# A change to a kernel

A Trainium2 kernel in Tile. Each change is traced through the code before it is run; then its result is given, and at the end why.

## The inputs

From the reference program:

~~~python
D_MODEL = 1024
BATCH = 1
SEQ = 256
DEPTH = 2
N_HEADS = 8
KV_HEADS = 2
GROUP = N_HEADS // KV_HEADS
HEAD_DIM = 64
Q_DIM = N_HEADS * HEAD_DIM
KV_DIM = KV_HEADS * HEAD_DIM
WINDOW = 128
BLOCK = 128
NUM_BUCKETS = 32
MAX_DISTANCE = 128
CONV_DIM = 512
CONV_WIDTH = 31
N_BRANCHES = 2
GATE_DIM = N_BRANCHES * D_MODEL
IN_DIM = Q_DIM + 2 * KV_DIM + 2 * CONV_DIM + GATE_DIM
D_FF = 2816
PLE_DIM = 256
NEG_INF = -1e9
kernel_name = "hybrid_gated_swa_conformer_encoder"
_drawn_inputs = setup_inputs
def setup_inputs(seed: int = 0) -> dict:
    key = jax.random.key(seed)
    ks = jax.random.split(key, 26)
    f32 = jnp.float32
    def w(k, shape, fan_in):
        return jax.random.normal(k, shape, f32) * (fan_in ** -0.5)
    def gain(k, shape):
        return 1.0 + 0.02 * jax.random.normal(k, shape, f32)
    L, D = DEPTH, D_MODEL
    return {
        "x": jax.random.normal(ks[0], (BATCH, SEQ, D), f32),
        "p": jax.random.normal(ks[1], (DEPTH, BATCH, SEQ, PLE_DIM), f32),
        "rel_bias": 0.1 * jax.random.normal(ks[2], (NUM_BUCKETS, N_HEADS), f32),
        "norm_ffn1": gain(ks[3], (L, D)),
        "w_ffn1_in": w(ks[4], (L, D, 2 * D_FF), D),
        "w_ffn1_out": w(ks[5], (L, D_FF, D), D_FF),
        "norm_mix": gain(ks[6], (L, D)),
        "w_in": w(ks[7], (L, D, IN_DIM), D),
        "q_norm": gain(ks[8], (L, HEAD_DIM)),
        "k_norm": gain(ks[9], (L, HEAD_DIM)),
        "sink": 0.5 * jax.random.normal(ks[10], (L, N_HEADS), f32),
        "conv_w": w(ks[11], (L, CONV_WIDTH, CONV_DIM), CONV_WIDTH),
        "conv_b": 0.02 * jax.random.normal(ks[12], (L, CONV_DIM), f32),
        "conv_ln_g": gain(ks[13], (L, CONV_DIM)),
        "conv_ln_b": 0.02 * jax.random.normal(ks[14], (L, CONV_DIM), f32),
        "w_attn_out": w(ks[15], (L, Q_DIM, D), Q_DIM),
        "w_conv_out": w(ks[16], (L, CONV_DIM, D), CONV_DIM),
        "w_o": w(ks[17], (L, D, D), D),
        "norm_ffn2": gain(ks[18], (L, D)),
        "w_ffn2_in": w(ks[19], (L, D, 2 * D_FF), D),
        "w_ffn2_out": w(ks[20], (L, D_FF, D), D_FF),
        "norm_pe": gain(ks[21], (L, D)),
        "w_pe_gate": w(ks[22], (L, D, D), D),
        "w_pe_proj": w(ks[23], (L, PLE_DIM, D), PLE_DIM),
    }
def setup_inputs(seed=0):
    import zlib
    import numpy as np
    out = dict(_drawn_inputs(seed))
    spreads = {}
    factors = {'rel_bias': 8.0,
     'norm_ffn1': 5.686,
     'norm_mix': 6.101,
     'q_norm': 8.0,
     'k_norm': 8.0,
     'sink': 8.0,
     'conv_b': 14.215,
     'conv_ln_g': 18.909,
     'conv_ln_b': 24.563,
     'norm_ffn2': 6.232,
     'norm_pe': 64.0}
    for name, (base, spread) in spreads.items():
        noise = np.random.default_rng([zlib.crc32(name.encode()), seed]).standard_normal(out[name].shape)
        drawn = base * np.exp(spread * noise) if base else spread * noise
        out[name] = __import__('jax').numpy.asarray(drawn.astype(out[name].dtype))
    for name, factor in factors.items():
        out[name] = (out[name] * factor).astype(out[name].dtype)
    return out
~~~

## The kernel

This version passes the check below. Parts that the changes do not touch are left out, as marked.

~~~python
import math
from contextlib import ExitStack
import concourse.bass as bass
import concourse.tile as tile
from concourse import mybir
from concourse.masks import make_identity
from concourse._compat import with_exitstack
F32 = mybir.dt.float32
F32R = mybir.dt.float32r
AF = mybir.ActivationFunctionType
ALU = mybir.AluOpType
AX = mybir.AxisListType
P = 128
T = 256
D = 1024
KD = D // P
L = 2
FF = 2816
KF = FF // P
HD = 64
QD = 512
CD = 512
KC = CD // P
TAPS = 31
PAD = TAPS // 2
GROUP = 4
NH = 8
PLE = 256
NREL = 512
NEG = -1e9
LOOK = 6
RAW_BUFS = 4
BACKGROUND = 800
WEIGHTS_LAG = 100
ATTN = 7
W_BUFS = 7
ROW = 64
G0, G1, G2 = 24, 16, 8
PLACE = 4
class Weights:
    def __init__(self, tc, raw_pool, w_pool):
        self.tc, self.nc = tc, tc.nc
        self.raw_pool, self.w_pool = raw_pool, w_pool
        self.units, self.specs = [], []
        self.raw, self.ready, self.held, self.hooks = {}, {}, {}, []
        self.next_load = self.next_prep = self.next_get = 0
        self.rest, self.pin, self.lag = 0, None, 0
    def unit(self, k, n, sources):
        self.units.append((k, n, sources))
        return len(self.units) - 1
    def spec(self, k, n, pieces):
        self.specs.append((k, n, pieces, False))
    def raw_spec(self, unit, k, c0, n):
        self.specs.append((k, n, [(unit, 0, c0, 0, n)], True))
    def limit(self):
        held = [p[0] for s in self.specs[self.next_get : self.next_prep] if s[3] for p in s[2]]
        return min(held) + RAW_BUFS - 1 if held else len(self.units) - 1
    def load_upto(self, u):
        while self.next_load <= min(u, self.limit(), len(self.units) - 1):
            k, n, sources = self.units[self.next_load]
            t = self.raw_pool.tile([P, KD * 256], F32, name="raw", tag="raw")
            v = t[:, : k * n].rearrange("p (k n) -> p k n", n=n)
            for place, src in sources:
                self.nc.sync.dma_start(place(v), src)
            self.raw[self.next_load] = v
            self.next_load += 1
    def prep_upto(self, i):
        nc = self.nc
        while self.next_prep <= min(i, len(self.specs) - 1):
            k, n, pieces, as_is = self.specs[self.next_prep]
            for u, *_ in pieces:
                self.load_upto(u + RAW_BUFS - 2)
                if u >= self.next_load:
                    return
            if as_is:
                ((u, k0, s0, _, w),) = pieces
                self.ready[self.next_prep] = self.raw[u][:, k0 : k0 + k, s0 : s0 + w]
                self.next_prep += 1
                continue
            hi = self.w_pool.tile([P, KD * P], F32R, name="w_hi")
            lo = self.w_pool.tile([P, KD * P], F32R, name="w_lo")
            hv = hi[:, : k * n].rearrange("p (k n) -> p k n", n=n)
            lv = lo[:, : k * n].rearrange("p (k n) -> p k n", n=n)
            for u, k0, s0, d0, w in pieces:
                src = self.raw[u][:, k0 : k0 + k, s0 : s0 + w]
                parts = (
                    nc.scalar.copy(out=hv[:, :, d0 : d0 + w], in_=src),
                    nc.vector.tensor_tensor(
                        out=lv[:, :, d0 : d0 + w],
                        in0=src,
                        in1=hv[:, :, d0 : d0 + w].bitcast(F32),
                        op=ALU.subtract,
                    ),
                )
                if self.pin:
                    for ins in parts:
                        self.pin(ins)
                    self.pin = None
            self.ready[self.next_prep] = (hv, lv)
            self.next_prep += 1
    def later(self, n, fn):
        self.hooks.append((self.next_get + n - 1, fn))
    def finish(self):
        for _, fn in self.hooks:
            fn()
        self.hooks = []
    def get(self):
        i = self.next_get
        due = [fn for at, fn in self.hooks if at <= i]
        self.hooks = [h for h in self.hooks if h[0] > i]
        for fn in due:
            fn()
        p0 = self.tc.cur_priority
        self.tc.cur_priority = p0 + self.lag
        self.prep_upto(i + LOOK - self.rest)
        self.tc.cur_priority = p0
        self.next_get += 1
        return self.ready.pop(i)
@with_exitstack
def encoder_kernel(ctx: ExitStack, tc: tile.TileContext, a: dict, out: bass.AP):
    nc = tc.nc
    PS = bass.MemoryType.PSUM
    const = ctx.enter_context(tc.tile_pool(name="const", bufs=1))
    raw_pool = ctx.enter_context(tc.tile_pool(name="raw_pool", bufs=RAW_BUFS))
    w_pool = ctx.enter_context(tc.tile_pool(name="w_pool", bufs=W_BUFS))
    gap0 = ctx.enter_context(tc.tile_pool(name="gap0", bufs=1))
    xp = ctx.enter_context(tc.tile_pool(name="xp", bufs=1))
    tmp = ctx.enter_context(tc.tile_pool(name="tmp", bufs=2))
    gap1 = ctx.enter_context(tc.tile_pool(name="gap1", bufs=1))
    edge = const.tile([P, 24], F32, name="edge")
    nc.gpsimd.memset(edge, 0.0)
    for gap, n in ((gap0, G0), (gap1, G1)):
        nc.gpsimd.memset(gap.tile([P, n], F32, name="gap"), 0.0)
    dram = ctx.enter_context(tc.tile_pool(name="dram", bufs=1, space=bass.MemoryType.DRAM))
    mmp = ctx.enter_context(tc.tile_pool(name="mmp", bufs=4, space=PS))
    atp = ctx.enter_context(tc.tile_pool(name="atp", bufs=2, space=PS))
    def mm_tile(name):
        return mmp.tile([P, 512], F32, name=name, tag="mm")
    def at_tile(name):
        return atp.tile([P, 1024], F32, name=name, tag="at")
    ident = const.tile([P, P], F32, name="ident")
    make_identity(nc, ident)
    x_ld = raw_pool.tile([P, 2, D], F32, name="x_ld", tag="raw")
    xv = a["x"][0].rearrange("(t p) d -> p t d", p=P)
    for i in range(4):
        s = slice(i * 256, (i + 1) * 256)
        nc.sync.dma_start(x_ld[:, :, s], xv[:, :, s])
    col = {}
    par = const.tile([P, 96], F32, name="par")
    def load_params(tile_, rows, load):
        r0 = 0
        for name in rows:
            if name in ("q_norm", "k_norm"):
                for hf in range(2):
                    load(tile_[r0 : r0 + L, hf * HD : (hf + 1) * HD], a[name])
                r0 += L
                continue
            n = a[name].shape[1] // P
            load(tile_[r0 : r0 + L * n, :], a[name].rearrange("l (k p) -> (l k) p", p=P))
            r0 += L * n
    def place_params(tile_, rows, c0):
        r0 = 0
        for name in rows:
            n = 1 if name in ("q_norm", "k_norm") else a[name].shape[1] // P
            col[name] = (c0 + r0, n)
            r0 += L * n
        ps = at_tile("ps_par")
        nc.tensor.transpose(ps[:, :r0], tile_[:r0, :], ident[:r0, :r0])
        nc.scalar.copy(out=par[:, c0 : c0 + r0], in_=ps[:, :r0])
        return c0 + r0
    rows_first = const.tile([L * KD, P], F32, name="rows_first")
    load_params(rows_first, ("norm_ffn1",), nc.scalar.dma_start)
    ws = Weights(tc, raw_pool, w_pool)
    def whole(v):
        return v
    def cols_unit(w, k, c0, n):
        return ws.unit(k, n, [(whole, w[: k * P, c0 : c0 + n].rearrange("(k p) n -> p k n", p=P))])
    def ffn_specs(w_in, w_out, quick=False):
        for j in range(KF // 2):
            if quick and j == 0:
                for c in range(2):
                    for c0 in (0, FF):
                        u = cols_unit(w_in, KD, c0 + c * P, P)
                        ws.spec(KD, P, [(u, 0, 0, 0, P)])
                continue
            ug = cols_unit(w_in, KD, j * 256, 256)
            uu = cols_unit(w_in, KD, FF + j * 256, 256)
            for c in range(2):
                ws.spec(KD, P, [(ug, 0, c * P, 0, P)])
                ws.spec(KD, P, [(uu, 0, c * P, 0, P)])
        for f in range(KD // 2):
            us = [
                ws.unit(n, 256, [(whole, w_out[k0 * P : (k0 + n) * P, f * 256 : (f + 1) * 256].rearrange("(k p) n -> p k n", p=P))])
                for k0, n in KGROUPS
            ]
            for c in range(2):
                for u, (_, n) in zip(us, KGROUPS):
                    ws.spec(n, P, [(u, 0, c * P, 0, P)])
    KGROUPS = [(0, 8), (8, 7), (15, 7)]
    def mix_specs(l):
        w = a["w_in"][l]
        c0 = QD + 2 * P
        def conv_specs(j, n):
            uv = cols_unit(w, KD, c0 + j * P, n * P)
            ug = cols_unit(w, KD, c0 + CD + j * P, n * P)
            for c in range(n):
                ws.spec(KD, P, [(uv, 0, c * P, 0, P)])
                ws.spec(KD, P, [(ug, 0, c * P, 0, P)])
        conv_specs(0, 2)
        ukv = cols_unit(w, KD, QD, 256)
        for i in range(2):
            ws.spec(KC, 256, [(ukv, i * KC, 0, 0, 256)])
        for i in range(2):
            uq = cols_unit(w[i * KC * P : (i + 1) * KC * P], KC, 0, QD)
            for k in range(0, KC, 2):
                ws.spec(2, QD, [(uq, k, 0, 0, QD)])
        conv_specs(2, 2)
        g0 = QD + 2 * P + 2 * CD
        for j in range(8):
            u = cols_unit(w, KD, g0 + j * 256, 256)
            for c in range(2):
                ws.spec(KD, P, [(u, 0, c * P, 0, P)])
        w = a["w_attn_out"][l]
        for j in range(2):
            src = w[:, j * 512 : (j + 1) * 512].rearrange("(v c p) n -> v p c n", v=2, p=HD)
            u = ws.unit(KC, 512, [
                (lambda v: v[0:HD], src[0]),
                (lambda v: v[HD : 2 * HD], src[1]),
            ])
            for c in range(2):
                ws.raw_spec(u, KC, c * 256, 256)
        w = a["w_conv_out"][l]
        for j in range(2):
            u = cols_unit(w, KC, j * 512, 512)
            for c in range(2):
                ws.raw_spec(u, KC, c * 256, 256)
        w = a["w_o"][l]
        for j in range(4):
            u = cols_unit(w, KD, j * 256, 256)
            for c in range(2):
                ws.spec(KD, P, [(u, 0, c * P, 0, P)])
    def pe_specs(l):
        up = cols_unit(a["w_pe_proj"][l], 2, 0, 1024)
        for c in range(2):
            ws.spec(2, 512, [(up, 0, c * 512, 0, 512)])
        for j in range(4):
            u = cols_unit(a["w_pe_gate"][l], KD, j * 256, 256)
            for c in range(2):
                ws.spec(KD, P, [(u, 0, c * P, 0, P)])
    for l in range(L):
        ffn_specs(a["w_ffn1_in"][l], a["w_ffn1_out"][l], quick=l == 0)
        mix_specs(l)
        ffn_specs(a["w_ffn2_in"][l], a["w_ffn2_out"][l])
        pe_specs(l)
    ones_d = const.tile([P, P], F32, name="ones_d")
    nc.gpsimd.memset(ones_d, 1.0 / D)
    eps6 = const.tile([P, 1], F32, name="eps6")
    nc.gpsimd.memset(eps6, 1e-6)
    eps5 = const.tile([P, 1], F32, name="eps5")
    nc.gpsimd.memset(eps5, 1e-5)
    def pcol(name, l, k):
        c0, n = col[name]
        return par[:, c0 + l * n + k : c0 + l * n + k + 1]
    def mm3(ps, w, x, first=True, last=True, k0=0, x_k0=0, n_k=None, cols=slice(0, P)):
        (wh, wl), (xh, xl) = w, x
        n_k = wh.shape[1] if n_k is None else n_k
        for k in range(n_k):
            kx = x_k0 + k
            f, e = first and k == 0, last and k == n_k - 1
            nc.tensor.matmul(ps, wh[:, k0 + k, cols], xh[:, kx, :], start=f, stop=False)
            nc.tensor.matmul(ps, wh[:, k0 + k, cols], xl[:, kx, :], start=False, stop=False)
            nc.tensor.matmul(ps, wl[:, k0 + k, cols], xh[:, kx, :], start=False, stop=e)
    def pair(name, x, fresh):
        if not fresh:
            ps = mm_tile(name).rearrange("p (c t) -> p c t", c=2)
            return ps, [lambda c=c: mm3(ps[:, c, :], ws.get(), x) for c in range(2)]
        ps = at_tile(name).rearrange("p (c t) -> p c t", c=2)[:, :, :T]
        w = []
        def start(c):
            w.append(ws.get())
            mm3(ps[:, c, :], w[c], x, last=False, n_k=KD - 1)
        def end():
            start(1)
            for c in range(2):
                mm3(ps[:, c, :], w[c], x, first=False, k0=KD - 1, x_k0=KD - 1, n_k=1)
        return ps, [lambda: start(0), end]
    x32 = xp.tile([P, KD, T], F32, name="x32", tag="x32")
    def rows(pool, k, name, **kw):
        t = pool.tile([P, k * T + ROW], F32R, name=name, **kw)
        return t[:, PLACE : PLACE + k * T].rearrange("p (k t) -> p k t", t=T)
    def new_x(tag, name):
        return tuple(rows(xp, KD, name + part, tag=tag + part) for part in "hl")
    pending = []
    def flush():
        while pending and gate.ready:
            pending.pop(0)()
    def flush_urgent():
        with tc.high_priority(offset=300):
            flush()
    def group(products, evac):
        for i, fn in enumerate(products):
            fn()
            if i == 0:
                flush()
        pending.append(evac)
    def rsqrt_of(ps, eps, name, **kw):
        sd = tmp.tile([P, T], F32, name="sd", bufs=1)
        nc.scalar.activation(out=sd, in_=ps, func=AF.Sqrt, bias=eps)
        r = tmp.tile([P, T], F32, name=name, **kw)
        nc.vector.reciprocal(out=r, in_=sd)
        return r
    def newton(r, v, n):
        t = tmp.tile([P, n], F32, name="nwt", tag=f"nwt{n}")
        nc.gpsimd.tensor_tensor(out=t, in0=r, in1=r, op=ALU.mult)
        nc.gpsimd.tensor_tensor(out=t, in0=t, in1=v, op=ALU.mult)
        nc.gpsimd.tensor_scalar(out=t, in0=t, scalar1=-0.5, scalar2=1.5, op0=ALU.mult, op1=ALU.add)
        nc.gpsimd.tensor_tensor(out=r, in0=r, in1=t, op=ALU.mult)
    def table(func):
        tc.keep_in_program_order(nc.scalar.preload_act_table(func))
    class gate:
        ready = True
    class Stat:
        def __init__(self):
            self.acc = None
        def add(self, src):
            if self.acc is None:
                self.acc = tmp.tile([P, T], F32, name="sq_acc", bufs=1)
                nc.scalar.activation(out=self.acc, in_=src, func=AF.Square)
                return
            sq = tmp.tile([P, T], F32, name="sq")
            nc.scalar.activation(out=sq, in_=src, func=AF.Square)
            nc.gpsimd.tensor_tensor(out=self.acc, in0=self.acc, in1=sq, op=ALU.add)
        def finish(self, after, tokens=False):
            gate.ready = False
            ws.later(after, lambda: self.done(tokens))
            return self
        def done(self, tokens):
            ps = mm_tile("ps_stat")
            nc.tensor.matmul(ps[:, :T], ones_d, self.acc, start=True, stop=True)
            if tokens:
                for t in range(2):
                    nc.tensor.matmul(
                        ps[:, T + 2 * t : T + 2 * t + 2], self.acc[:, t * P : (t + 1) * P], ones_d[:, 0:2],
                        start=True, stop=True,
                    )
            gate.ready = True
            self.r = rsqrt_of(ps[:, :T], eps6, "r_x", bufs=1)
            if tokens:
                m = ps[:, T : T + 4]
                sd = tmp.tile([P, 4], F32, name="sd_tok")
                nc.scalar.activation(out=sd, in_=m, func=AF.Sqrt, bias=eps6)
                self.r_tok = tmp.tile([P, 4], F32, name="r_tok")
                nc.vector.reciprocal(out=self.r_tok, in_=sd)
                self.eps_tok = tmp.tile([P, 4], F32, name="eps_tok")
                nc.vector.tensor_scalar(
                    out=self.eps_tok, in0=m, scalar1=1e-6, scalar2=1e-6, op0=ALU.add, op1=ALU.mult
                )
    def emit_x(k, gain, xn, stat):
        src = x32[:, k, :]
        nc.scalar.activation(out=xn[0][:, k, :], in_=src, func=AF.Copy, scale=gain)
        nc.vector.scalar_tensor_tensor(
            out=xn[1][:, k, :], in0=src, scalar=gain, in1=xn[0][:, k, :].bitcast(F32),
            op0=ALU.mult, op1=ALU.subtract,
        )
        stat.add(src)
    def bcast(r, n):
        return r.unsqueeze(1).broadcast_to([P, n, T])
    def split(dst, src, c=None):
        hi, lo = dst
        nc.scalar.copy(out=hi, in_=src)
        nc.vector.tensor_tensor(out=lo, in0=src, in1=hi.bitcast(F32), op=ALU.subtract)
    x_cur = new_x("xa", "x0")
    stat = Stat()
    with tc.manual_schedule(engines={mybir.EngineType.Activation, mybir.EngineType.DVE}):
        n_par = place_params(rows_first, ("norm_ffn1",), 0)
        xT = {}
        def keep_x(k):
            copy = nc.scalar.copy if k % 2 else nc.vector.tensor_copy
            copy(out=x32[:, k, :], in_=xT[k])
        for k in range(KD):
            xT[k] = (mm_tile if 2 <= k < 6 else at_tile)("ps_xt")[:, :T]
            for t in range(2):
                nc.tensor.transpose(xT[k][:, t * P : (t + 1) * P], x_ld[:, t, k * P : (k + 1) * P], ident)
            gain = pcol("norm_ffn1", 0, k)
            xh, xl = (x[:, k, :] for x in x_cur)
            nc.scalar.activation(out=xh, in_=xT[k], func=AF.Copy, scale=gain)
            nc.vector.scalar_tensor_tensor(
                out=xl, in0=xT[k], scalar=gain, in1=xh.bitcast(F32), op0=ALU.mult, op1=ALU.subtract
            )
            if k >= 2:
                keep_x(k - 2)
        ws.prep_upto(0)
        keep_x(KD - 2)
        keep_x(KD - 1)
        ws.prep_upto(1)
        for k in range(KD):
            stat.add(x32[:, k, :])
    r_cur = stat.finish(5)
    late = {}
    rows_late = ("norm_mix", "norm_ffn2", "norm_pe", "conv_b", "conv_ln_g", "conv_ln_b", "q_norm", "k_norm")
    def late_loads(hp):
        def load(dst, src):
            tc.keep_in_program_order(nc.sync.dma_start(dst, src))
        row_ld = hp.tile([80, P], F32, name="rows_late")
        load_params(row_ld, rows_late, load)
        cw_ld = hp.tile([TAPS * KC, L, P], F32, name="cw_ld")
        for l in range(L):
            load(cw_ld[:, l, :], a["conv_w"][l].rearrange("t (c p) -> (t c) p", p=P))
        onehot = hp.tile([33, NREL], F32, name="onehot")
        load(onehot, a["onehot"])
        rb = const.tile([33, NH], F32, name="rb")
        nc.gpsimd.memset(rb[32:33, :], NEG)
        load(rb[0:32, :], a["rel_bias"])
        sink = const.tile([P, L * NH], F32, name="sink")
        load(sink, a["sink"].rearrange("l h -> (l h)").partition_broadcast(P))
        late["sink"] = sink
        late["ld"] = row_ld, cw_ld, onehot, rb
    def late_params():
        place_params(late["ld"][0], rows_late, n_par)
    def late_tables(hp):
        _, cw_ld, onehot, rb = late.pop("ld")
        cw = const.tile([P, L, TAPS, KC], F32, name="cw")
        for l in range(L):
            ps = at_tile("ps_cw")
            nc.tensor.transpose(ps[:, : TAPS * KC], cw_ld[:, l, :], ident[: TAPS * KC, : TAPS * KC])
            nc.scalar.copy(out=cw[:, l].rearrange("p t c -> p (t c)"), in_=ps[:, : TAPS * KC])
        late["cw"] = cw
        kg = const.tile([P, L], F32, name="kg")
        cq, ck = col["q_norm"][0], col["k_norm"][0]
        nc.vector.scalar_tensor_tensor(
            out=kg, in0=par[:, cq : cq + L], scalar=HD ** -0.5, in1=par[:, ck : ck + L], op0=ALU.mult, op1=ALU.mult
        )
        late["kg"] = kg
        ps = at_tile("ps_rb")
        nc.tensor.matmul(ps[:NH, :NREL], rb, onehot, start=True, stop=True)
        tb = hp.tile([NH, NREL], F32, name="tb")
        nc.vector.tensor_copy(tb, ps[:NH, :NREL])
        late["tb"] = tb
    def late_write():
        tb_d = dram.tile([NH, NREL], F32, name="tb_d")
        tc.keep_in_program_order(nc.sync.dma_start(tb_d, late.pop("tb")))
        late["tb_d"] = tb_d
    def late_bias():
        bias = const.tile([P, NH, 3 * P], F32, name="bias")
        base = late.pop("tb_d")[:, :]
        skew = bass.AP(base.tensor, base.offset, [[1, P], [NREL, NH], [1, 3 * P]])
        tc.keep_in_program_order(nc.sync.dma_start(bias, skew))
        late["bias"] = bias
    def ffn(hp, l, x_in, stat_in, gain_name, xn, stat, hooks):
        h = tuple(rows(hp, KF, "h_" + part) for part in ("hi", "lo"))
        def gate_up(j):
            ps, products = pair("ps_gu", x_in, j == 0)
            def evac():
                gu = tmp.tile([P, 2, T], F32, name="gu")
                nc.vector.tensor_tensor(
                    out=gu, in0=ps, in1=bcast(stat_in.r, 2), op=ALU.mult
                )
                sg = tmp.tile([P, T], F32, name="sg")
                nc.scalar.activation(out=sg, in_=gu[:, 0, :], func=AF.Silu)
                hh = tmp.tile([P, T], F32, name="hh")
                nc.vector.tensor_tensor(out=hh, in0=sg, in1=gu[:, 1, :], op=ALU.mult)
                split((h[0][:, j, :], h[1][:, j, :]), hh)
            group(products, evac)
        def down(f):
            ps = mm_tile("ps_fo")
            def evac():
                nc.vector.scalar_tensor_tensor(
                    out=x32[:, f, :], in0=ps[:, :T], scalar=0.5, in1=x32[:, f, :], op0=ALU.mult, op1=ALU.add
                )
                emit_x(f, pcol(gain_name, l, f), xn, stat)
            group(
                [
                    lambda i=i, k0=k0: mm3(ps[:, :T], ws.get(), h, first=i == 0, last=i == 2, x_k0=k0)
                    for i, (k0, n) in enumerate(KGROUPS)
                ],
                evac,
            )
        for j in range(KF):
            if j in hooks:
                hooks[j]()
            gate_up(j)
        for f in range(KD):
            down(f)
        flush_urgent()
    def mix(l, u, st, xn, stat):
        cw, kg, bias, sink = (late[n] for n in ("cw", "kg", "bias", "sink"))
        with tc.tile_pool(name="mix_pool", bufs=1) as mp:
            nc.gpsimd.memset(mp.tile([P, G2], F32, name="gap"), 0.0)
            cpad = mp.tile([P, KC, T + 2 * PAD], F32, name="cpad", tag="cpad")
            nc.gpsimd.memset(cpad[:, :, 0:PAD], 0.0)
            nc.gpsimd.memset(cpad[:, :, PAD + T :], 0.0)
            y = mp.tile([P, KC, T], F32, name="y")
            background = tc.cur_priority + BACKGROUND
            ws.lag = WEIGHTS_LAG
            def tap(i, t):
                src = cpad[:, i, t : t + T]
                w = cw[:, l, t, i : i + 1]
                if t == 0:
                    nc.vector.tensor_scalar(
                        out=y[:, i, :], in0=src, scalar1=w, scalar2=pcol("conv_b", l, i), op0=ALU.mult, op1=ALU.add
                    )
                else:
                    nc.vector.scalar_tensor_tensor(
                        out=y[:, i, :], in0=src, scalar=w, in1=y[:, i, :], op0=ALU.mult, op1=ALU.add
                    )
            def conv_in(i):
                ps, products = pair("ps_c", u, i == 0)
                def evac():
                    cc = tmp.tile([P, 2, T], F32, name="gu")
                    nc.vector.tensor_tensor(
                        out=cc, in0=ps, in1=bcast(st.r, 2), op=ALU.mult
                    )
                    sg = tmp.tile([P, T], F32, name="sg")
                    nc.scalar.activation(out=sg, in_=cc[:, 1, :], func=AF.Sigmoid)
                    nc.vector.tensor_tensor(out=cpad[:, i, PAD : PAD + T], in0=sg, in1=cc[:, 0, :], op=ALU.mult)
                    p0 = tc.cur_priority
                    for t in range(TAPS):
                        tc.cur_priority = background + KC * t + i
                        tap(i, t)
                    tc.cur_priority = p0
                group(products, evac)
            for i in range(2):
                conv_in(i)
            vt = mp.tile([P, 2, P], F32, name="vt")
            kn = mp.tile([P, 2, P], F32, name="kn")
            kT = mp.tile([P, T], F32, name="kT")
            def head_norms(ps, heads):
                n = 2 * heads
                ms = tmp.tile([P, n], F32, name="ms", tag=f"ms{n}", bufs=1)
                r = tmp.tile([P, n], F32, name="rh", tag=f"rh{n}", bufs=1)
                for t in range(2):
                    for h in range(heads):
                        junk = tmp.tile([P, HD], F32, name="junk")
# ... lines 534 to 537 left out
                for t in range(2):
                    s = slice(t * heads, (t + 1) * heads)
                    nc.gpsimd.tensor_scalar(
                        out=ms[:, s], in0=ms[:, s], scalar1=st.eps_tok[:, 2 * t : 2 * t + 1], scalar2=None, op0=ALU.add
                    )
                nc.scalar.activation(out=r, in_=ms, func=AF.Sqrt)
# ... lines 544 to 546 left out
            def keys_values():
                ps = at_tile("ps_kv").rearrange("p (t n) -> p t n", t=2)
                def half(i):
                    wh, wl = ws.get()
                    for t in range(2):
                        ts = slice(t * P, (t + 1) * P)
                        for k in range(KC):
                            kx = i * KC + k
                            o_ = ps[:, t, 0 : 2 * P]
                            nc.tensor.matmul(o_, u[0][:, kx, ts], wh[:, k, :], start=kx == 0, stop=False)
                            nc.tensor.matmul(o_, u[0][:, kx, ts], wl[:, k, :], start=False, stop=False)
                            nc.tensor.matmul(o_, u[1][:, kx, ts], wh[:, k, :], start=False, stop=kx == KD - 1)
                def evac():
                    for t in range(2):
                        nc.scalar.activation(
                            out=vt[:, t, :], in_=ps[:, t, P : 2 * P], func=AF.Copy,
                            scale=st.r_tok[:, 2 * t : 2 * t + 1],
                        )
                    rk = head_norms(ps, 2)
                    for t in range(2):
                        for h in range(2):
                            s = slice(h * HD, (h + 1) * HD)
                            nc.scalar.activation(
                                out=kn[:, t, s], in_=ps[:, t, s], func=AF.Copy,
                                scale=rk[:, 2 * t + h : 2 * t + h + 1],
                            )
                    ws.later(5, turn)
                def turn():
                    pt = mm_tile("ps_kt")
                    for t in range(2):
                        nc.tensor.transpose(pt[:, t * P : (t + 1) * P], kn[:, t, :], ident)
                    nc.scalar.activation(out=kT, in_=pt[:, :T], func=AF.Copy, scale=kg[:, l : l + 1])
                group([lambda i=i: half(i) for i in range(2)], evac)
            keys_values()
            qn = mp.tile([P, 2, GROUP, 2, HD], F32, name="qn", tag="sqq")
            qT = mp.tile([P, GROUP, T], F32, name="qT")
            def queries():
                ps = at_tile("ps_q").rearrange("p (t n) -> p t n", t=2)
                def part(i):
                    wh, wl = ws.get()
                    for t in range(2):
                        ts = slice(t * P, (t + 1) * P)
                        for k in range(2):
                            kx = 2 * i + k
                            o_ = ps[:, t, :]
                            nc.tensor.matmul(o_, u[0][:, kx, ts], wh[:, k, :], start=kx == 0, stop=False)
                            nc.tensor.matmul(o_, u[0][:, kx, ts], wl[:, k, :], start=False, stop=False)
                            nc.tensor.matmul(o_, u[1][:, kx, ts], wh[:, k, :], start=False, stop=kx == KD - 1)
                def evac():
                    rq = head_norms(ps, NH)
                    for t in range(2):
                        for h in range(NH):
                            nc.scalar.activation(
                                out=qn[:, t, h % GROUP, h // GROUP, :], in_=ps[:, t, h * HD : (h + 1) * HD],
                                func=AF.Copy, scale=rq[:, t * NH + h : t * NH + h + 1],
                            )
                    ws.later(4, turn)
                def turn():
                    pt = at_tile("ps_qt").rearrange("p (c t) -> p c t", c=GROUP)
                    for c in reversed(range(GROUP)):
                        for t in reversed(range(2)):
                            turned = nc.tensor.transpose(
                                pt[:, c, t * P : (t + 1) * P], qn[:, t, c].rearrange("p v d -> p (v d)"), ident
                            )
                            if (c, t) != (GROUP - 1, 1):
                                tc.keep_in_program_order(turned)
                    for c in range(0, GROUP, 2):
                        nc.scalar.copy(
                            out=qT[:, c : c + 2, :].rearrange("p c (t q) -> p (c t) q", q=P),
                            in_=pt[:, c : c + 2, :].rearrange("p c (t q) -> p (c t) q", q=P)[:, :, ::-1],
# ... lines 617 to 619 left out
            o = mp.tile([P, GROUP, T], F32, name="o")
            sc = {}
            def scores(qb):
                ps = [at_tile("ps_s").rearrange("p (c k) -> p c k", c=GROUP) for _ in range(2)]
                for c in range(GROUP):
                    for v in range(2):
                        mm = nc.tensor.matmul(
                            ps[v][:, c, :],
                            qT[v * HD : (v + 1) * HD, c, qb * P : (qb + 1) * P],
                            kT[v * HD : (v + 1) * HD, :],
                            start=True, stop=True,
                        )
                        if (c, v) != (0, 0):
                            tc.keep_in_program_order(mm)
                for v in range(2):
                    softmax(qb, v, ps[v])
            def softmax(qb, v, ps):
                s = mp.tile([P, GROUP, T], F32, name="s", tag="s", bufs=2)
                off = P - qb * P
                nm = tmp.tile([P, GROUP], F32, name="nm")
                for c in range(GROUP):
# ... lines 641 to 645 left out
                    )
                nc.gpsimd.tensor_scalar(out=nm, in0=nm, scalar1=-1.0, scalar2=None, op0=ALU.mult)
                den = tmp.tile([P, GROUP], F32, name="den")
                for c in range(GROUP):
# ... lines 650 to 652 left out
                    )
                hs = slice(l * NH + v * GROUP, l * NH + (v + 1) * GROUP)
                es = tmp.tile([P, GROUP], F32, name="es")
                nc.gpsimd.tensor_tensor(out=es, in0=nm, in1=sink[:, hs], op=ALU.add)
                nc.scalar.activation(out=es, in_=es, func=AF.Exp)
                nc.gpsimd.tensor_tensor(out=den, in0=den, in1=es, op=ALU.add)
                nc.vector.reciprocal(out=den, in_=den)
                for c in range(GROUP):
                    nc.scalar.activation(out=s[:, c, :], in_=s[:, c, :], func=AF.Copy, scale=den[:, c : c + 1])
                sc[qb, v] = s
            def attend(qb, v):
                s = sc.pop((qb, v))
                ps = at_tile("ps_pt").rearrange("p (b c q) -> p b c q", b=2, c=GROUP)
                for c in reversed(range(GROUP)):
                    for b in range(2):
                        turned = nc.tensor.transpose(ps[:, b, c, :], s[:, c, b * P : (b + 1) * P], ident)
                        if (c, b) != (GROUP - 1, 0):
                            tc.keep_in_program_order(turned)
                pT = mp.tile([P, 2, GROUP * P], F32, name="pTs", tag="pTs", bufs=2)
                nc.scalar.copy(out=pT, in_=ps.rearrange("p b c q -> p b (c q)"))
                sc[qb, v] = pT
            def gather(qb):
                pT = [sc.pop((qb, v)) for v in range(2)]
                ps = mm_tile("ps_o")
                for b in range(2):
                    for v in (1, 0):
                        mm = nc.tensor.matmul(
                            ps[v * HD : (v + 1) * HD, :],
                            vt[:, b, v * HD : (v + 1) * HD], pT[v][:, b, :],
                            start=b == 0, stop=b == 1,
                        )
                        if (b, v) != (0, 1):
                            tc.keep_in_program_order(mm)
                ov = ps.rearrange("p (c q) -> p c q", c=GROUP)
                nc.scalar.copy(out=o[:, :, qb * P : (qb + 1) * P], in_=ov[:, :, ::-1])
            for at, fn in (
                (0, lambda: scores(0)), (3, lambda: attend(0, 0)), (4, lambda: attend(0, 1)),
                (6, lambda: scores(1)), (7, lambda: gather(0)), (9, lambda: attend(1, 0)),
                (10, lambda: attend(1, 1)), (12, lambda: gather(1)),
            ):
                ws.later(at + ATTN, fn)
            for i in range(2, KC):
                conv_in(i)
            g = mp.tile([P, 2 * KD, T], F32, name="g")
            def gates(i):
                ps, products = pair("ps_g", u, False)
                def evac():
                    nc.vector.tensor_tensor(out=g[:, i : i + 2, :], in0=ps, in1=bcast(st.r, 2), op=ALU.mult)
                group(products, evac)
            def squash(i):
                gs = g[:, i : i + 4, :]
                tc.keep_in_program_order(nc.scalar.activation(out=gs, in_=gs, func=AF.Sigmoid))
            for i in range(0, 2 * KD, 2):
                gates(i)
                if i == 12:
                    for k in (0, 4, 8):
                        squash(k)
            def products(ps, x):
                w = ws.get()
                for c in range(2):
                    for k in range(KC):
                        nc.tensor.matmul(
                            ps[:, c * T : (c + 1) * T], w[:, k, c * P : (c + 1) * P], x[:, k, :],
                            start=k == 0, stop=k == KC - 1,
                        )
            def attn_out(f):
                ps = mm_tile("ps_ao")
                def evac():
                    gs = g[:, f : f + 2, :]
                    nc.vector.tensor_tensor(out=gs, in0=ps.rearrange("p (c t) -> p c t", c=2), in1=gs, op=ALU.mult)
                group([lambda: products(ps, o)], evac)
            yn = mp.tile([P, 2, CD], F32, name="yn", tag="sqq")
            def ln_by_token():
                mv = tmp.tile([P, 2, 2], F32, name="mv")
                ps = []
                for t in range(2):
                    ps.append(mm_tile("ps_yt"))
                    for i in range(KC):
                        nc.tensor.transpose(ps[t][:, i * P : (i + 1) * P], y[:, i, t * P : (t + 1) * P], ident)
                    six = tmp.tile([P, 6], F32, name="six")
                    nc.vector.bn_stats(out=six, in_=ps[t])
                    nc.vector.bn_aggr(out=mv[:, t, :], in_=six)
                rs = tmp.tile([P, 2], F32, name="rs")
# ... lines 736 to 743 left out
            def ln_by_channel():
                for i in range(0, KC, 2):
                    ps = mm_tile("ps_yc").rearrange("p (f t) -> p f t", f=2)
                    for f in range(2):
                        for t in range(2):
                            nc.tensor.transpose(
                                ps[:, f, t * P : (t + 1) * P], yn[:, t, (i + f) * P : (i + f + 1) * P], ident
                            )
# ... lines 752 to 771 left out
            def conv_out(f):
                ps = mm_tile("ps_co")
                def evac():
                    gs = g[:, KD + f : KD + f + 2, :]
                    nc.vector.tensor_tensor(out=gs, in0=ps.rearrange("p (c t) -> p c t", c=2), in1=gs, op=ALU.mult)
                    nc.vector.tensor_tensor(out=gs, in0=gs, in1=g[:, f : f + 2, :], op=ALU.add)
                    yh, yl = ym[f // KC]
                    split((yh[:, f % KC : f % KC + 2, :], yl[:, f % KC : f % KC + 2, :]), gs)
                group([lambda: products(ps, y)], evac)
            for f in range(0, KD, 2):
                conv_out(f)
            flush()
            def mix_out(f, n):
                ps = at_tile("ps_wo").rearrange("p (c t) -> p c t", c=2)[:, :, :T] if n == 2 else None
                ps = [mm_tile("ps_wo")[:, :T]] if n == 1 else [ps[:, c, :] for c in range(2)]
                def evac():
                    for c in range(n):
                        k = f + c
                        nc.vector.tensor_tensor(out=x32[:, k, :], in0=ps[c], in1=x32[:, k, :], op=ALU.add)
                        emit_x(k, pcol("norm_ffn2", l, k), xn, stat)
                def some(c, w, k0, k1):
                    for i in range(2):
                        a0, a1 = max(k0, i * KC), min(k1, (i + 1) * KC)
                        if a0 < a1:
                            mm3(ps[c], w, ym[i], first=a0 == 0, last=a1 == KD, k0=a0, x_k0=a0 - i * KC, n_k=a1 - a0)
                def all_():
                    if n == 1:
                        return some(0, ws.get(), 0, KD)
                    w = []
                    for c in range(2):
                        w.append(ws.get())
                        some(c, w[c], 0, KD - 2)
                    for c in range(2):
                        some(c, w[c], KD - 2, KD)
# ... lines 806 to 811 left out
    def embed(l, x_in, st, xn, stat):
# ... lines 813 to 815 left out
        def project(i):
            pe[i] = at_tile("ps_pp").rearrange("p (f t) -> p f t", t=T)
            for f in range(4):
                mm3(pe[i][:, f, :], pw[i], pl, cols=slice(f * P, (f + 1) * P))
        def one(f):
            ps = mm_tile("ps_pe")
            def evac():
                sg = tmp.tile([P, T], F32, name="sg")
                nc.vector.tensor_tensor(out=sg, in0=ps[:, :T], in1=st.r, op=ALU.mult)
                nc.scalar.activation(out=sg, in_=sg, func=AF.Sigmoid)
                hh = tmp.tile([P, T], F32, name="hh")
                nc.vector.tensor_tensor(out=hh, in0=pe[f // 4][:, f % 4, :], in1=sg, op=ALU.mult)
                nc.vector.tensor_tensor(out=x32[:, f, :], in0=hh, in1=x32[:, f, :], op=ALU.add)
                if xn is not None:
                    emit_x(f, pcol("norm_ffn1", l + 1, f), xn, stat)
                elif f < KD - 1:
                    ws.later(2, lambda: put(f))
            group([lambda: mm3(ps[:, :T], ws.get(), x_in)], evac)
        def put(f):
            po = mm_tile("ps_out")
            for t in range(2):
                nc.tensor.transpose(po[:, t * P : (t + 1) * P], x32[:, f, t * P : (t + 1) * P], ident)
            ot = tmp.tile([P, 2, P], F32, name="ot", tag="hh")
            nc.scalar.copy(out=ot, in_=po[:, :T].rearrange("p (t q) -> p t q", t=2))
            nc.sync.dma_start(out[0].rearrange("(t p) d -> p t d", p=P)[:, :, f * P : (f + 1) * P], ot)
# ... lines 841 to 847 left out
        ws.rest, ws.pin = 0, tc.keep_in_program_order
# ... lines 849 to 851 left out
    def embed_load(l):
        p_ld = tmp.tile([P, 2, PLE], F32, name="p_ld", tag="gu")
        tc.keep_in_program_order(nc.sync.dma_start(p_ld, a["p"][l, 0].rearrange("(t p) e -> p t e", p=P)))
        late["p_ld"] = p_ld
    def embed_input(hp):
        p_ld = late.pop("p_ld")
        pT = tuple(rows(hp, 2, "pT_" + part) for part in "hl")
        ps = mm_tile("ps_pt")
        for e in range(2):
            for t in range(2):
                nc.tensor.transpose(
                    ps[:, e * T + t * P : e * T + (t + 1) * P], p_ld[:, t, e * P : (e + 1) * P], ident
                )
        split(pT, ps.rearrange("p (e t) -> p e t", e=2))
        late["pT"] = pT
    st = r_cur
    for l in range(L):
        with tc.tile_pool(name="ffn1_pool", bufs=1) as hp:
# ... lines 870 to 872 left out
        x_cur, st = xn, stat.finish(3, tokens=True)
        xn, stat = new_x("xa", f"xf{l}"), Stat()
        mix(l, x_cur, st, xn, stat)
        x_cur, st = xn, stat.finish(3)
        with tc.tile_pool(name="ffn2_pool", bufs=1) as hp:
# ... lines 878 to 884 left out
def rel_onehot():
    import numpy as np
    rel = np.arange(NREL) - 255
    n = np.abs(rel)
    nf = np.maximum(n, 1).astype(np.float32)
    large = 8 + (np.log(nf / np.float32(8)) / np.float32(math.log(16)) * np.float32(8)).astype(np.int32)
    bucket = np.where(rel > 0, 16, 0) + np.where(n < 8, n, np.minimum(large, 15))
    m = np.zeros((33, NREL), np.float32)
    m[np.where(n <= 128, bucket, 32), np.arange(NREL)] = 1.0
    return m
_INS = [
# ... lines 896 to 899 left out
def kernel(**inputs):
# ... lines 901 to 905 left out
    for name in _INS + ["onehot"]:
        v = rel_onehot() if name == "onehot" else np.ascontiguousarray(inputs[name])
        arrays[f"in_{name}_dram"] = v
        args[name] = nc.dram_tensor(f"in_{name}_dram", v.shape, mybir.dt.from_np(v.dtype), kind="ExternalInput").ap()
    out = nc.dram_tensor("out_0_dram", (1, T, D), F32, kind="ExternalOutput").ap()
# ... lines 911 to 915 left out
~~~

## The check

Each version is built for the chip and then run in the instruction-level simulator with its race detector on. The run must end, and the outputs must be finite and agree with the reference within bounds. A version can fail by a data race, a semaphore race, a deadlock, NaN or inf, wrong values, a read of memory that it has not written, or a refusal by the build. The simulator fills memory that was never written with NaN and refuses most reads of bytes that still belong to an earlier tile. Tile gives a tile its slot at its first write; tiles of one tag take their slots in the order in which the code first writes them, while other ready work may be reordered; a deadlock over slots is found when the kernel is built.

## Change 1, to the kernel above

~~~diff
--- before.py
+++ after.py
@@ -33,6 +33,7 @@
 BACKGROUND = 800
 WEIGHTS_LAG = 100
 ATTN = 7
+WARM, BRIDGE = 7, 4
 W_BUFS = 7
 ROW = 64
 G0, G1, G2 = 24, 16, 8
@@ -44,7 +45,7 @@
         self.units, self.specs = [], []
         self.raw, self.ready, self.held, self.hooks = {}, {}, {}, []
         self.next_load = self.next_prep = self.next_get = 0
-        self.rest, self.pin, self.lag = 0, None, 0
+        self.rest, self.pin, self.lag, self.parts = 0, None, 0, 1
     def unit(self, k, n, sources):
         self.units.append((k, n, sources))
         return len(self.units) - 1
@@ -81,14 +82,16 @@
             lo = self.w_pool.tile([P, KD * P], F32R, name="w_lo")
             hv = hi[:, : k * n].rearrange("p (k n) -> p k n", n=n)
             lv = lo[:, : k * n].rearrange("p (k n) -> p k n", n=n)
-            for u, k0, s0, d0, w in pieces:
-                src = self.raw[u][:, k0 : k0 + k, s0 : s0 + w]
+            step = k // self.parts
+            for a, (u, k0, s0, d0, w) in ((a, p) for a in range(0, k, step) for p in pieces):
+                at = slice(a, a + step)
+                src = self.raw[u][:, k0 + a : k0 + a + step, s0 : s0 + w]
                 parts = (
-                    nc.scalar.copy(out=hv[:, :, d0 : d0 + w], in_=src),
+                    nc.scalar.copy(out=hv[:, at, d0 : d0 + w], in_=src),
                     nc.vector.tensor_tensor(
-                        out=lv[:, :, d0 : d0 + w],
+                        out=lv[:, at, d0 : d0 + w],
                         in0=src,
-                        in1=hv[:, :, d0 : d0 + w].bitcast(F32),
+                        in1=hv[:, at, d0 : d0 + w].bitcast(F32),
                         op=ALU.subtract,
                     ),
                 )
@@ -138,8 +141,15 @@
         return mmp.tile([P, 512], F32, name=name, tag="mm")
     def at_tile(name):
         return atp.tile([P, 1024], F32, name=name, tag="at")
+    ones_d = const.tile([P, P], F32, name="ones_d")
+    nc.gpsimd.memset(ones_d, 1.0 / D)
     ident = const.tile([P, P], F32, name="ident")
     make_identity(nc, ident)
+    warm = at_tile("ps_warm")
+    def work(n):
+        for _ in range(n):
+            tc.keep_in_program_order(nc.tensor.matmul(warm[:, :P], ones_d, ones_d, start=True, stop=True))
+    work(WARM)
     x_ld = raw_pool.tile([P, 2, D], F32, name="x_ld", tag="raw")
     xv = a["x"][0].rearrange("(t p) d -> p t d", p=P)
     for i in range(4):
@@ -252,8 +262,6 @@
         mix_specs(l)
         ffn_specs(a["w_ffn2_in"][l], a["w_ffn2_out"][l])
         pe_specs(l)
-    ones_d = const.tile([P, P], F32, name="ones_d")
-    nc.gpsimd.memset(ones_d, 1.0 / D)
     eps6 = const.tile([P, 1], F32, name="eps6")
     nc.gpsimd.memset(eps6, 1e-6)
     eps5 = const.tile([P, 1], F32, name="eps5")
@@ -270,7 +278,12 @@
             nc.tensor.matmul(ps, wh[:, k0 + k, cols], xh[:, kx, :], start=f, stop=False)
             nc.tensor.matmul(ps, wh[:, k0 + k, cols], xl[:, kx, :], start=False, stop=False)
             nc.tensor.matmul(ps, wl[:, k0 + k, cols], xh[:, kx, :], start=False, stop=e)
-    def pair(name, x, fresh):
+    def by_pass(ps, w, x, n_k):
+        (wh, wl), (xh, xl) = w, x
+        for i, (wa, xa) in enumerate(((wh, xh), (wh, xl), (wl, xh))):
+            for k in range(n_k):
+                nc.tensor.matmul(ps, wa[:, k, :], xa[:, k, :], start=i == 0 and k == 0, stop=False)
+    def pair(name, x, fresh, early=False):
         if not fresh:
             ps = mm_tile(name).rearrange("p (c t) -> p c t", c=2)
             return ps, [lambda c=c: mm3(ps[:, c, :], ws.get(), x) for c in range(2)]
@@ -278,7 +291,10 @@
         w = []
         def start(c):
             w.append(ws.get())
-            mm3(ps[:, c, :], w[c], x, last=False, n_k=KD - 1)
+            if early:
+                by_pass(ps[:, c, :], w[c], x, KD - 1)
+            else:
+                mm3(ps[:, c, :], w[c], x, last=False, n_k=KD - 1)
         def end():
             start(1)
             for c in range(2):
@@ -369,16 +385,16 @@
         hi, lo = dst
         nc.scalar.copy(out=hi, in_=src)
         nc.vector.tensor_tensor(out=lo, in0=src, in1=hi.bitcast(F32), op=ALU.subtract)
-    x_cur = new_x("xa", "x0")
+    x_first = x_cur = new_x("xa", "x0")
     stat = Stat()
     with tc.manual_schedule(engines={mybir.EngineType.Activation, mybir.EngineType.DVE}):
         n_par = place_params(rows_first, ("norm_ffn1",), 0)
         xT = {}
         def keep_x(k):
-            copy = nc.scalar.copy if k % 2 else nc.vector.tensor_copy
+            copy = nc.scalar.copy if k in (5, 7) else nc.vector.tensor_copy
             copy(out=x32[:, k, :], in_=xT[k])
         for k in range(KD):
-            xT[k] = (mm_tile if 2 <= k < 6 else at_tile)("ps_xt")[:, :T]
+            xT[k] = (mm_tile if k >= 2 else at_tile)("ps_xt")[:, :T]
             for t in range(2):
                 nc.tensor.transpose(xT[k][:, t * P : (t + 1) * P], x_ld[:, t, k * P : (k + 1) * P], ident)
             gain = pcol("norm_ffn1", 0, k)
@@ -387,12 +403,16 @@
             nc.vector.scalar_tensor_tensor(
                 out=xl, in0=xT[k], scalar=gain, in1=xh.bitcast(F32), op0=ALU.mult, op1=ALU.subtract
             )
-            if k >= 2:
-                keep_x(k - 2)
+            if k in (1, 3):
+                keep_x(k - 1)
+                keep_x(k)
+        work(BRIDGE)
+        ws.parts = 2
         ws.prep_upto(0)
-        keep_x(KD - 2)
-        keep_x(KD - 1)
+        ws.parts = 1
         ws.prep_upto(1)
+        for k in range(4, KD):
+            keep_x(k)
         for k in range(KD):
             stat.add(x32[:, k, :])
     r_cur = stat.finish(5)
@@ -449,7 +469,7 @@
     def ffn(hp, l, x_in, stat_in, gain_name, xn, stat, hooks):
         h = tuple(rows(hp, KF, "h_" + part) for part in ("hi", "lo"))
         def gate_up(j):
-            ps, products = pair("ps_gu", x_in, j == 0)
+            ps, products = pair("ps_gu", x_in, j == 0, early=x_in is x_first)
             def evac():
                 gu = tmp.tile([P, 2, T], F32, name="gu")
                 nc.vector.tensor_tensor(
~~~

### Trace

**Step 1: the hunks in order.**
- Constants `WARM, BRIDGE = 7, 4`.
- `Weights` gains `parts`, 1 by default.
- `prep_upto` cuts each ACT copy and DVE subtract along k into `parts` pieces, touching `w_hi`, `w_lo` and `raw`.
- `ones_d` and its memset move up. A new tile `warm` comes from `at_tile` (tag "at", 2 banks, `bufs=2`), and `work(7)` writes it.
- The old `ones_d` lines go.
- `by_pass` and `early` change the matmul order in `pair`'s `start`.
- `x_first` names the first pair of x tiles.
- `keep_x` uses ACT only for k = 5 and 7. The `xT` tiles use "at" for k = 0, 1 and "mm" for k = 2..7.
- `keep_x` runs for 0, 1 after k = 1, for 2, 3 after k = 3, and for 4..7 after the weight preparation. `work(BRIDGE)` comes after the loop.
- `gate_up` passes `early`.

**Step 2: does the k split cover the tile?** Spec 0 is `ws.spec(KD, P, [(u, 0, 0, 0, P)])`, so k = 8, parts = 2, step = 4 and a = 0, 4. The destinations are `hv[:, 0:4]` and `hv[:, 4:8]`; the sources are `raw[:, 0:4]` and `raw[:, 4:8]`. All eight k rows are written once. With parts = 1, step = k, a takes only 0, and the pieces are the old ones, also for k = 7, 4 or 2. The loop variable `a` is local to the method, which uses no kernel argument of that name. `ws.parts = 1` stands before `prep_upto(1)`, so no odd k meets parts = 2.

**Step 3: operands of the warm matmuls.** `ones_d` is [128,128] F32 in SBUF, and `nc.gpsimd.memset(ones_d, 1.0 / D)` writes it before `work(WARM)` reads it. The output `warm[:, :P]` is 128 fp32, 512 bytes, inside one bank. Each matmul starts and stops its own group. Nothing reads the result. The later use of `ones_d` in `Stat.done` finds the same name and value.

**Step 4: does `by_pass` leave the sum intact?** For c = 0 it issues 7 matmuls of wh·xh, then 7 of wh·xl, then 7 of wl·xh. Only i = 0, k = 0 has `start=True`. `end` adds k = 7 through `mm3(..., first=False, k0=KD - 1, ...)`, whose last matmul has `stop=True`. The 24 products equal the old ones. In the [P,1024] tile, c = 0 starts at column 0 and c = 1 at column 512, which are different 2 KiB banks, so c = 1's start cannot clear c = 0's bits. This closes.

**Step 5: how long does `warm` hold its slot?** The tag "at" has two slots, A and B. `warm` is first written by `work(WARM)` and takes A. A tile is released only after all its accessors. The last accessors of `warm` are the four matmuls of `work(BRIDGE)`, traced after the k loop. Slot A is therefore held across the whole loop unless the bridge can move ahead of it.

**Step 6: first trips through slot B.** `place_params` writes `ps_par` in B, and `nc.scalar.copy(out=par...)` reads it and lets B go. At k = 0, `xT[0]` from `at_tile` takes B. Its readers are the ACT activation for xh(0), the DVE operation for xl(0), and `keep_x(0)`, a DVE `tensor_copy`. At k = 0 the test `if k in (1, 3)` is false, so `keep_x(0)` is not emitted yet. At k = 1, `xT[1]` also comes from `at_tile`. It needs A or B: A waits for the bridge, B for `keep_x(0)`.

**Step 7: can `keep_x(0)` run first?** The block is `tc.manual_schedule(engines={Activation, DVE})`, so DVE keeps the written order: xl(0), xl(1), `keep_x(0)`, `keep_x(1)`. xl(1) has `in0=xT[1]`, so it waits for the transposes into `xT[1]`. Those wait for a slot, and B is freed only by `keep_x(0)`, which stands behind xl(1). That branch is a cycle.

**Step 8: can the bridge run first and free A?** Each bridge matmul goes through `tc.keep_in_program_order`, so on TensorE it stays behind the preceding transposes. On the strong reading, these include the ones into `xT[1]`: a cycle at once. A weaker reading ties it only to its neighbour, the last transpose into `xT[7]`. Tag "mm" has 4 slots; `xT[2]`..`xT[5]` fill them. `xT[6]` and `xT[7]` need releases. The earliest are `keep_x(2)` and `keep_x(3)`, emitted at k = 3 on DVE, again behind xl(1). So `xT[7]` also needs `xT[1]`, and the cycle closes on this reading too.

**Step 9: was it satisfiable before?** Without `warm`, `ps_par` took one slot, `xT[0]` the other and `xT[1]` the slot freed by `ps_par`. The third live tile is what the change adds: `warm`, `xT[0]` and `xT[1]` are live together with two slots.

**Step 10: remaining places.** `keep_x(4..7)` after `prep_upto(1)` still precede the `stat.add` loop that reads `x32`. Weight preparation uses no PSUM slot. `x_in is x_first` only selects the matmul order; the call that passes it is in left-out lines, and both orders give a complete sum.

**Step 11: weighing.** The split, the moved memset and `by_pass` hold. The forecast rests on tag "at": three tiles must be live with two slots, the releases standing behind the waiting write in enforced order. No ready-work reordering avoids it, as ACT and DVE are in manual order and the bridge is pinned. The build should report a slot deadlock before any value is computed.

Verdict before the run: it deadlocks (chance of passing: 5 in 100).

### Result

The version deadlocked.

~~~text
DeadlockException: Deadlock detected!
Tile raw_185 (needed by I-186, InstDMACopy from kernel.py::65) is waiting for a slot of tag 'raw' (without tag= or offset=, a tile's tag is its name) of pool 'raw_pool' (bufs=4); all of that tag's slots are held by raw_173, raw_175, raw_177, x_ld_105.
Tile ps_xt_130 (needed by I-131, InstMatmult from kernel.py::399) is waiting for a slot of tag 'at' of pool 'atp' (bufs=2); all of that tag's slots are held by ps_warm_97, ps_xt_125.
Tile ps_xt_159 (needed by I-160, InstMatmult from kernel.py::399) is waiting for a slot of tag 'mm' of pool 'mmp' (bufs=4); all of that tag's slots are held by ps_xt_137, ps_xt_142, ps_xt_149, ps_xt_154.
If the tiles on a line above must be live at the same time, raise bufs= for their tag or give some of them another tag.
  line 931, in kernel: with tile.TileContext(nc, schedule_with_timeline_sim=True) as tc:
~~~

## Trying a fix

Steps 5 to 7 found it: `ps_xt_130` is `xT[1]`, shut out of 'at' by `ps_warm_97` and `ps_xt_125` (`xT[0]`). The repair frees `warm`'s slot between bursts: `work` takes a tile per call, keeping both bursts and needing no third slot.

~~~diff
--- before.py
+++ after.py
@@ -146,6 +146,6 @@
     ident = const.tile([P, P], F32, name="ident")
     make_identity(nc, ident)
-    warm = at_tile("ps_warm")
     def work(n):
+        warm = at_tile("ps_warm")
         for _ in range(n):
             tc.keep_in_program_order(nc.tensor.matmul(warm[:, :P], ones_d, ones_d, start=True, stop=True))
~~~

The first warm tile ends with its seven matmuls, so `ps_par`, `xT[0]` and `xT[1]` pass through two slots. `keep_x(0)` then follows xl(1) and frees a slot for the bridge's tile; `keep_x(1)` frees one for the first `ps_gu`. In 'mm', `keep_x(2)` and `keep_x(3)` free slots for `xT[6]` and `xT[7]`. The remaining risk is a hidden fault in the left-out lines or the pinned order, which looks small. Chance of passing: 90 in 100.

The patched version passed the check.

The run confirms that the four bridge matmuls build and run with a tile of their own; it was not run on a chip. The patch cures the fault for the check and adds no order: the bridge needs `keep_x(0)` done, and the transposes into `xT[7]` already wait for `keep_x(3)`, later on DVE. Both bursts stay. The k split and `by_pass` passed only together, so neither is proven alone.

## Why change 1 failed

A slot is given back after the tile's last access, and `atp` has `bufs=2`. With the change `warm` keeps one slot until `work(BRIDGE)`, which is pinned behind the loop's transposes. `xT[0]` keeps the other until `keep_x(0)`, which stands on DVE behind the operation that reads `xT[1]`, so `xT[1]` can never get a slot. Before the change only `ps_par`, `xT[0]` and `xT[1]` needed the tag early in the loop, and `ps_par` was free after its copy into `par`. `xT[6]` and `xT[7]` took slots that `keep_x(0)` and `keep_x(1)` had freed, at k = 2 and k = 3.

On a chip. The build stops while the instructions are being ordered, so no program exists and nothing reaches a chip.

The trace in hindsight. The forecast was right, and steps 5 to 8 decided it. Step 8's count of the "mm" tiles also agrees with the message.

Step 8 left open how far `tc.keep_in_program_order` reaches and closed the cycle on both readings; the result does not say which one holds. The "raw" line of the message was not foreseen; it follows from the same stop, since `x_ld` keeps its slot while transposes still have to read it. Step 10 rested in part on left-out lines, the call that hands `x_first` to `ffn`. The pass of the patched version agrees, for the simulator, with what steps 2 and 4 say of the k split and `by_pass`.

To carry over. When a change adds a scratch PSUM tile that is used before and after a loop, count it as live through the whole loop against its tag's `bufs`, and check whether the release that the next tile needs stands, in an order that is kept, behind work that itself waits for that tile.
